# A change to a kernel

A Trainium2 kernel in raw Bass. Each change is traced through the code before it is run; then its result is given, and at the end why.

## The inputs

From the reference program:

~~~python
D_MODEL = 1024
BATCH = 1
SEQ = 256
DEPTH = 1
HEAD_DIM = 64
DSWA_PATTERNS = ((128, 1), (512, 4), (2048, 16))
DSWA_HEADS_PER_GROUP = 4
DSWA_GROUPS = len(DSWA_PATTERNS)
DSWA_HEADS = DSWA_GROUPS * DSWA_HEADS_PER_GROUP
FOX_HEADS = 8
ATTN_BLOCK = 128
NUM_BUCKETS = 32
MAX_DISTANCE = 2048
N_EXPERTS = 32
TOP_K = 4
D_FF_EXPERT = D_MODEL
SWIGLU_LIMIT = 7.0
SWIGLU_ALPHA = 1.702
EXPERT_BLOCK = 256
RMS_EPS = 1e-6
NEG_INF = -1e30
DSWA_WIDTH = DSWA_HEADS * HEAD_DIM
DSWA_OUT_WIDTH = DSWA_HEADS_PER_GROUP * HEAD_DIM
FOX_WIDTH = FOX_HEADS * HEAD_DIM
IN_PROJ_WIDTH = 3 * DSWA_WIDTH + 3 * FOX_WIDTH + FOX_HEADS + 2 * D_MODEL
kernel_name = "hybrid_dilated_fox_moe_layer"
_drawn_inputs = setup_inputs
def setup_inputs(seed: int = 0) -> dict:
    key = jax.random.key(seed)
    ks = jax.random.split(key, 20)
    f32 = jnp.float32
    nrm = lambda k, shape, s: jax.random.normal(k, shape, f32) * s
    return {
        "x": nrm(ks[0], (BATCH, SEQ, D_MODEL), 1.0),
        "ln1_g": 1.0 + nrm(ks[1], (DEPTH, D_MODEL), 0.02),
        "w_in": nrm(ks[2], (DEPTH, D_MODEL, IN_PROJ_WIDTH), D_MODEL ** -0.5),
        "b_forget": jnp.linspace(1.0, 6.0, FOX_HEADS, dtype=f32)[None, :] + nrm(ks[3], (DEPTH, FOX_HEADS), 0.1),
        "b_gate": nrm(ks[4], (DEPTH, 2 * D_MODEL), 0.1),
        "q_norm_a": 1.0 + nrm(ks[5], (DEPTH, HEAD_DIM), 0.02),
        "k_norm_a": 1.0 + nrm(ks[6], (DEPTH, HEAD_DIM), 0.02),
        "q_norm_b": 1.0 + nrm(ks[7], (DEPTH, HEAD_DIM), 0.02),
        "k_norm_b": 1.0 + nrm(ks[8], (DEPTH, HEAD_DIM), 0.02),
        "rel_bias": nrm(ks[9], (NUM_BUCKETS, DSWA_HEADS), 0.5),
        "w_branch_a": nrm(ks[10], (DEPTH, DSWA_OUT_WIDTH, D_MODEL), DSWA_OUT_WIDTH ** -0.5),
        "w_branch_b": nrm(ks[11], (DEPTH, FOX_WIDTH, D_MODEL), FOX_WIDTH ** -0.5),
        "w_out": nrm(ks[12], (DEPTH, D_MODEL, D_MODEL), D_MODEL ** -0.5),
        "ln2_g": 1.0 + nrm(ks[13], (DEPTH, D_MODEL), 0.02),
        "w_router": nrm(ks[14], (DEPTH, D_MODEL, N_EXPERTS), D_MODEL ** -0.5),
        "b_router": nrm(ks[15], (DEPTH, N_EXPERTS), 0.01),
        "w_gate_up": nrm(ks[16], (DEPTH, N_EXPERTS, D_MODEL, 2 * D_FF_EXPERT), D_MODEL ** -0.5),
        "b_gate_up": nrm(ks[17], (DEPTH, N_EXPERTS, 2 * D_FF_EXPERT), 0.01),
        "w_down": nrm(ks[18], (DEPTH, N_EXPERTS, D_FF_EXPERT, D_MODEL), D_FF_EXPERT ** -0.5),
        "b_down": nrm(ks[19], (DEPTH, N_EXPERTS, D_MODEL), 0.01),
    }
def setup_inputs(seed=0):
    import zlib
    import numpy as np
    out = dict(_drawn_inputs(seed))
    spreads = {}
    factors = {'ln1_g': 2.784,
     'b_gate': 2.881,
     'q_norm_a': 6.904,
     'k_norm_a': 4.896,
     'q_norm_b': 7.674,
     'k_norm_b': 3.592,
     'b_gate_up': 23.79,
     'b_down': 27.471,
     'ln2_g': 2.683,
     'b_router': 4.064}
    for name, (base, spread) in spreads.items():
        noise = np.random.default_rng([zlib.crc32(name.encode()), seed]).standard_normal(out[name].shape)
        drawn = base * np.exp(spread * noise) if base else spread * noise
        out[name] = __import__('jax').numpy.asarray(drawn.astype(out[name].dtype))
    for name, factor in factors.items():
        out[name] = (out[name] * factor).astype(out[name].dtype)
    return out
~~~

## The kernel

This version passes the check below. Parts that the changes do not touch are left out, as marked.

~~~python
from contextlib import ExitStack
import numpy as np
import concourse.bass as bass
from concourse import mybir
F32 = mybir.dt.float32
I32 = mybir.dt.int32
U32 = mybir.dt.uint32
ALU = mybir.AluOpType
ACT = mybir.ActivationFunctionType
AX_X = mybir.AxisListType.X
P = 128
D = 1024
SEQ = 256
TT = SEQ // P
KB = D // P
HD = 64
GROUPS, SLOTHEADS = 3, 4
AH = GROUPS * SLOTHEADS
AW = AH * HD
FH = 8
FW = FH * HD
EPS = 1e-6
NEG = -1e30
NB = 32
NE = 32
TOPK = 4
LIMIT, ALPHA = 7.0, 1.702
SLOTS = 64
MAXPASS = SEQ // SLOTS
BIG = 10000.0
RING = 6
SLOT = 4096
BANK = 512
QKW = 2 * AW + 2 * FW
VW = AW + FW
IN_CHUNKS = [
# ... lines 37 to 49 left out
NQK = 6
NIN = len(IN_CHUNKS)
NSMALL = 12
GATE0 = 8
QK_BATCHES = [(0, 4, 0), (4, 2, 0), (6, 4, 1), (10, 2, 1), (12, 4, 2), (16, 4, 3)]
FLIP_AT = 2
TOEP = 2 * P + P
PAIRS = ([("a", t, s) for t in range(TT) for s in (0, 2)]
         + [("b", t, s) for t in range(TT) for s in (0, 2, 4, 6)])
NPAIR = len(PAIRS)
NPA = 2 * TT
NU = 2 * NPAIR
NUA = 2 * NPA
def keys(p):
    return (PAIRS[p][1] + 1) * P
def width(p):
    return keys(p) * (GROUPS if PAIRS[p][0] == "a" else 1)
def blocks(p):
    kind, t, _ = PAIRS[p]
    return [(i, g, k) for i in range(2) for g in range(GROUPS if kind == "a" else 1) for k in range(t + 1)]
PIECES = [(p, blocks(p)[n:n + 4]) for p in range(NPAIR) for n in range(0, len(blocks(p)), 4)]
NGATE = TT * (NIN - GATE0)
def attention_order():
    order, filled = [], 0
    def fill(count):
        nonlocal filled
        for _ in range(min(count, NGATE * KB - filled)):
            order.append(("fill", filled))
            filled += 1
# ... lines 79 to 86 left out
        for i, (v, _) in enumerate(PIECES):
# ... lines 88 to 95 left out
ATTENTION = attention_order()
def build(nc, a, out):
    with ExitStack() as ctx:
        def sb(name, shape, dt=F32):
            return ctx.enter_context(nc.sbuf_tensor(name, shape, dt))
        def sem(name):
            return ctx.enter_context(nc.semaphore(name))
        ring = [sb(f"ring{i}", [P, SLOT]) for i in range(RING)]
        ps = [ctx.enter_context(nc.psum_tensor(f"ps{i}", [P, 2 * BANK], F32)) for i in range(4)]
        def bank(i):
            return ps[i // 2][:, (i % 2) * BANK:(i % 2 + 1) * BANK]
        xres = sb("xres", [P, TT, D])
        reg_n = sb("reg_n", [P, TT * D])
        reg_t = sb("reg_t", [P, KB * SEQ])
        reg_a = sb("reg_a", [P, TT * QKW])
        reg_b = sb("reg_b", [P, TT * QKW])
        vals = sb("vals", [P, TT, VW])
        gates = sb("gates", [P, TT, 2 * D])
        reg_r = sb("reg_r", [P, AH * SEQ])
        h = reg_n[:, :].rearrange("p (t d) -> p t d", t=TT)
        gate_bias = reg_n[:, :]
        merged = h
        xflat = xres[:, :, :].rearrange("p t d -> p (t d)")
# ... lines 119 to 121 left out
        hT = reg_t[:, :].rearrange("p (k s) -> p k s", k=KB)
        oT = reg_t[:, 0:6 * SEQ].rearrange("p (k s) -> p k s", k=6)
        qk = reg_a[:, :].rearrange("p (t d) -> p t d", t=TT)
        sq = reg_b[:, 2048:2048 + TT * BANK].rearrange("p (t d) -> p t d", t=TT)
        qkT = reg_b[:, :].rearrange("p (k s) -> p k s", k=QKW // P)
        mT = reg_b[:, 0:KB * SEQ].rearrange("p (k s) -> p k s", k=KB)
        bgu = reg_b[:, 2048:4096]
        bdown = reg_b[:, 4096:5120]
        toep = reg_r[:, :].rearrange("p (h c) -> p h c", h=AH)
        prod = reg_r[:, 0:2048].rearrange("p (i b c) -> p i b c", i=2, b=2)
        onehot = reg_b[0:NB, 0:TOEP]
        rmask = reg_b[0:AH, TOEP:2 * TOEP]
        rrow = reg_b[0:AH, 2 * TOEP:3 * TOEP]
        rel = reg_b[0:NB, 3 * TOEP:3 * TOEP + AH]
        vflat = vals[:, :, :].rearrange("p t d -> p (t d)")
# ... lines 137 to 139 left out
        GT = vflat[0:NE, 2 * hw:2 * hw + SEQ]
        logits, mask, G, posm = (vflat[:, 3 * hw + i * TT * NE:3 * hw + (i + 1) * TT * NE]
                                 .rearrange("p (t e) -> p t e", t=TT) for i in range(4))
        at = [0]
        def take(n):
            at[0] += n
            assert at[0] <= TT * QKW
            return reg_a[:, at[0] - n:at[0]]
        probs = [take(2 * GROUPS * SEQ).rearrange("p (i c) -> p i c", i=2) for _ in range(2)]
        probsT = [take(BANK) for _ in range(4)]
        at[0] = 0
        xT = take(KB * SLOTS).rearrange("p (k s) -> p k s", k=KB)
        glu_g, glu_u, glu_s, mid = [take(2 * P) for _ in range(4)]
        midT = take(4 * P).rearrange("p (j b s) -> p j b s", j=2, b=2)
        yb = take(BANK)
        pick = take(TT * SLOTS).rearrange("p (t s) -> p t s", t=TT)
        gpick = take(TT * P).rearrange("p (t s) -> p t s", t=TT)
        gpickT = take(TT * P)
        sel_e = take(SLOTS)
        cols = take(5)
        take(3)
        table = take(5 * (MAXPASS * NE + 1)).rearrange("p (e c) -> p e c", c=5)
        zeros = h[:, 0, 0:SEQ]
        ident = sb("ident", [P, P])
        anti = sb("anti", [P, P])
        ones = sb("ones", [P, P])
# ... lines 166 to 169 left out
        slot_no = sb("slot_no", [P, P])
# ... lines 171 to 198 left out
        cmax = sb("cmax", [P, 1])
        over = sb("over", [P, MAXPASS - 1])
        more = sb("more", [P, 1])
        counts = sb("counts", [P, 2], I32)
        scratch = nc.dram_tensor("rel_rows", [AH * TOEP], F32, kind="Internal")
        landed = [sem(f"landed{i}") for i in range(RING)]
        used = sem("used")
        x_in, g1_in, rel_op_in, small_in = sem("x_in"), sem("g1_in"), sem("rel_op_in"), sem("small_in")
        gbias_in, ebias_in, x2_in = sem("gbias_in"), sem("ebias_in"), sem("x2_in")
# ... lines 208 to 220 left out
        oT_ps, oT_act, oT_dve, br_ps, br_mul, merged_ok = (sem(n) for n in (
            "oT_ps", "oT_act", "oT_dve", "br_ps", "br_mul", "merged_ok"))
        mT_ps, mT_ok, wo_ps, x1_ok = (sem(n) for n in ("mT_ps", "mT_ok", "wo_ps", "x1_ok"))
# ... lines 224 to 226 left out
            "lg_ps", "lg_ok", "tops", "topm", "gexp2", "rt", "mask_ok"))
        pos_ps, GT_ps, GT_ok, tab_ok, cnt_ok = (sem(n) for n in ("pos_ps", "GT_ps", "GT_ok", "tab_ok", "cnt_ok"))
        zero_ok = sem("zero_ok")
        col_ok, pick_ok, xg_ps, xg_ok, gp_ps, gp_ok = (sem(n) for n in (
            "col_ok", "pick_ok", "xg_ps", "xg_ok", "gp_ps", "gp_ok"))
        gu_ps, g_ok, sig_ok, u_ok, ug_ok, mid_ok, midT_ps, midT_ok = (sem(n) for n in (
            "gu_ps", "g_ok", "sig_ok", "u_ok", "ug_ok", "mid_ok", "midT_ps", "midT_ok"))
        dn_ps, yb_ok, scat = sem("dn_ps"), sem("yb_ok"), sem("scat")
        fin, stored = sem("fin"), sem("stored")
        n_pre = NIN + 4
        lands = [[16 * (i // RING + 1)] for i in range(n_pre)]
        extra = {NIN % RING: NIN}
        def landing(n):
            s = n % RING
            return 16 * (n // RING + 1) + (16 if s in extra and n >= extra[s] else 0)
        pre_land = [max([landing(n) for n in range(n_pre) if n % RING == s]) for s in range(RING)]
        PER = 6
        def eslot(c):
            return (n_pre + c) % RING
        w_in = a["w_in"][0]
        def expert_load(eng, e, c):
            slot = ring[eslot(c)]
            if c < 4:
                j, kh = c // 2, c % 2
                src = a["w_gate_up"][0][bass.ds(e, 1)].rearrange(
                    "o (p k) (w j c) -> p (o k) w j c", k=KB, w=2, j=2)[:, kh * 4:kh * 4 + 4, :, j, :]
                dst = slot[:, :].rearrange("p (k w c) -> p k w c", k=4, w=2)
                for w in range(2):
                    eng.dma_start(dst[:, :, w, :], src[:, :, w, :]).then_inc(landed[eslot(c)], 16)
            else:
                kh = c - 4
                src = a["w_down"][0][bass.ds(e, 1)].rearrange("o (k p) c -> p (o k) c", p=P)[:, kh * 4:kh * 4 + 4, :]
                eng.dma_start(slot[:, :].rearrange("p (k c) -> p k c", k=4), src).then_inc(landed[eslot(c)], 16)
        def eland(c):
            return 32 if c < 4 else 16
        block = ctx.enter_context(nc.Block())
        @block.sync
        def _(sp):
            for t in range(TT):
                sp.dma_start(xres[:, t, :], a["x"][0, t * P:(t + 1) * P, :]).then_inc(x_in, 16)
            for n, (c0, w, _) in enumerate(IN_CHUNKS):
                if n >= RING:
                    sp.wait_ge(proj, 2 * (n - RING + 1))
                sp.dma_start(ring[n % RING][:, 0:KB * w].rearrange("p (k c) -> p k c", k=KB),
                             w_in.rearrange("(p k) c -> p k c", k=KB)[:, :, c0:c0 + w]).then_inc(landed[n % RING], 16)
            def in_chunk_read(n):
                if n < GATE0:
                    sp.wait_ge(proj, 2 * (n + 1))
                else:
                    sp.wait_ge(gate_ps, TT * (n - GATE0 + 1))
            wbr = [(NIN, 0, a["w_branch_a"][0], 0, 2), (NIN, 2, a["w_branch_b"][0], 0, 2),
                   (NIN + 1, 0, a["w_branch_b"][0], 2, 2), (NIN + 2, 0, a["w_out"][0], 0, 4),
                   (NIN + 3, 0, a["w_out"][0], 4, 4)]
            for n, k0, w, b0, nb in wbr:
                in_chunk_read(n - RING)
                sp.dma_start(ring[n % RING][:, k0 * D:(k0 + nb) * D].rearrange("p (k c) -> p k c", k=nb),
                             w.rearrange("(k p) c -> p k c", p=P)[:, b0:b0 + nb, :]).then_inc(landed[n % RING], 16)
            for c in range(PER):
                if c < 2:
                    in_chunk_read(NIN - 2 + c)
                elif c < 4:
                    sp.wait_ge(br_ps, 2 * TT)
                else:
                    sp.wait_ge(wo_ps, 2 * TT)
                if c == 2:
                    sp.wait_ge(oT_ps, 2)
                    for t in range(TT):
                        sp.dma_start(xres[:, t, :], a["x"][0, t * P:(t + 1) * P, :]).then_inc(x2_in, 16)
                expert_load(sp, 0, c)
            def refill(t, e):
                for c in range(PER):
                    if c in (0, 2, 4):
                        sp.wait_ge(used, t * 3 + (c // 2 - 2))
                    elif c < 4:
                        sp.wait_ge(gu_ps, t * 2 + (c // 2 - 1))
                    else:
                        sp.wait_ge(dn_ps, t)
                    expert_load(sp, e, c)
            with sp.Fori(1, NE) as e:
                refill(e, e)
            sp.wait_ge(cnt_ok, 3)
            passes = sp.value_load(counts[0:1, 1:2], min_val=1, max_val=MAXPASS)
            with sp.If(passes > 1):
                with sp.Fori(1, passes) as q:
                    with sp.Fori(0, NE) as e:
                        refill(q * NE + e, e)
            for t in range(TT):
                sp.wait_ge(fin, t + 1)
                sp.dma_start(out[0, t * P:(t + 1) * P, :], xres[:, t, :]).then_inc(stored, 16)
            sp.wait_ge(stored, 16 * TT)
        @block.gpsimd
        def _(pool):
            pool.memset(ones[:, :], 1.0).then_inc(consts, 1)
            pool.memset(zeros, 0.0).then_inc(consts, 1)
            pool.wait_ge(consts, 2)
            pool.affine_select(out=ident[:, :], in_=zeros[:, 0:P], compare_op=ALU.not_equal, fill=1.0, base=0,
                               pattern=[[-1, P]], channel_multiplier=1).then_inc(consts, 1)
            pool.affine_select(out=tri_le[:, :], in_=ones[:, :], compare_op=ALU.is_ge, fill=0.0, base=0,
                               pattern=[[1, P]], channel_multiplier=-1).then_inc(consts, 1)
            pool.affine_select(out=tri_lt[:, :], in_=ones[:, :], compare_op=ALU.is_gt, fill=0.0, base=0,
                               pattern=[[1, P]], channel_multiplier=-1).then_inc(consts, 1)
            pool.affine_select(out=causal[:, :], in_=zeros, compare_op=ALU.is_ge, fill=NEG, base=P,
                               pattern=[[-1, SEQ]], channel_multiplier=1).then_inc(consts, 1)
            pool.iota(iota_i[:, :], pattern=[[0, 2], [1, SLOTS]], base=0, channel_multiplier=0).then_inc(consts, 1)
            pool.iota(exp_i[:, :], pattern=[[1, NE]], base=0, channel_multiplier=0).then_inc(consts, 1)
            pool.iota(thr_i[:, :], pattern=[[SLOTS, MAXPASS - 1]], base=SLOTS, channel_multiplier=0).then_inc(consts, 1)
            pool.wait_ge(consts, 9)
            pool.tensor_copy(slot_no[:, :], iota_i[:, :]).then_inc(consts, 1)
            pool.tensor_copy(exp_no[:, :], exp_i[:, :]).then_inc(consts, 1)
            pool.tensor_copy(thr[:, :], thr_i[:, :]).then_inc(consts, 1)
            pool.affine_select(out=anti[:, :], in_=zeros[:, 0:P], compare_op=ALU.not_equal, fill=1.0, base=1 - P,
                               pattern=[[1, P]], channel_multiplier=1).then_inc(consts, 1)
            for c in range(NQK):
                s0, w, _, d0 = [x for x in IN_CHUNKS[c][2] if x[2] == "qk"][0]
                for t in range(TT):
                    pool.wait_ge((ev_act, ev_dve)[t], c + 1)
                    if c:
                        pool.wait_ge(qsum, TT * c)
                    q = qk[:, t, d0:d0 + w]
                    pool.tensor_tensor(sq[:, t, 0:w], q, q, ALU.mult).then_inc(qsq, 1)
            pool.wait_ge(gbias_in, 16)
            for i in range(NGATE):
                pool.wait_ge(gate_raw, i + 1)
                o = (i // TT) * BANK
                g = gates[:, i % TT, o:o + BANK]
                pool.tensor_tensor(g, g, gate_bias[:, o:o + BANK], ALU.add).then_inc(gate_z, 1)
            pool.wait_ge(tab_ok, 1)
            pool.wait_ge(cnt_ok, 3)
            steps = pool.value_load(counts[0:1, 0:1], min_val=NE, max_val=MAXPASS * NE)
            def select(t, first):
                pool.tensor_copy(cols, table[:, bass.ds(t, 1), :].rearrange("p o c -> p (o c)")).then_inc(col_ok, 1)
                pool.wait_ge(col_ok, t + 1)
                if not first:
                    pool.wait_ge(xg_ps, t)
                    pool.wait_ge(gp_ps, t)
                    pool.wait_ge(gu_ps, 2 * t)
                pool.tensor_tensor(sel_e, ones[:, 0:SLOTS], cols[:, 4:5].to_broadcast([P, SLOTS]), ALU.mult)
                for tt in range(TT):
                    pool.tensor_scalar(pick[:, tt, :], slot_no[:, 0:SLOTS], cols[:, tt:tt + 1], None, ALU.is_equal)
                for tt in range(TT):
                    last = pool.tensor_scalar(gpick[:, tt, :], slot_no[:, :], cols[:, tt:tt + 1],
                                              cols[:, 2 + tt:3 + tt], ALU.is_equal, ALU.mult)
                last.then_inc(pick_ok, 1)
            select(0, True)
            with pool.Fori(0, steps) as t:
                pool.wait_ge(pick_ok, t + 1)
                select(t + 1, False)
        @block.scalar
        def _(act):
            act.dma_start(g1[:, :], a["ln1_g"][0].rearrange("(p k) -> p k", k=KB)).then_inc(g1_in, 16)
            for dst, src in ((rel, a["rel_bias"]), (onehot, a["bucket_onehot"]), (rmask, a["reach_mask"])):
                act.dma_start(dst, src).then_inc(rel_op_in, 16)
            small = [
                (fbias[:, :], a["b_forget"][0:1, :].to_broadcast([P, FH])),
# ... lines 381 to 460 left out
                               accum_out=esum[:, t:t + 1]).then_inc(gexp2, 1)
            act.wait_ge(GT_ps, 1)
            act.activation(GT, bank(5)[0:NE, 0:SEQ], ACT.Copy).then_inc(GT_ok, 1)
            act.wait_ge(cnt_ok, 3)
            steps = act.value_load(counts[0:1, 0:1], min_val=NE, max_val=MAXPASS * NE)
            act.wait_ge(gp_ps, 1)
            act.activation(gpickT, bank(7)[:, 0:TT * P], ACT.Copy).then_inc(gp_ok, 1)
            with act.Fori(0, steps) as t:
                for j in range(2):
                    act.wait_ge(g_ok, 2 * t + j + 1)
                    act.activation(glu_s, glu_g, ACT.Sigmoid, scale=ALPHA).then_inc(sig_ok, 1)
                for j in range(2):
                    act.wait_ge(midT_ps, 2 * t + j + 1)
                    act.activation(midT[:, j, :, :].rearrange("p b s -> p (b s)"), bank(7)[:, 0:2 * P],
                                   ACT.Copy).then_inc(midT_ok, 1)
                act.wait_ge(dn_ps, t + 1)
                act.activation(yb, bank(6), ACT.Copy).then_inc(yb_ok, 1)
                act.wait_ge(gp_ps, t + 2)
                act.wait_ge(scat, t + 1)
                act.activation(gpickT, bank(7)[:, 0:TT * P], ACT.Copy).then_inc(gp_ok, 1)
        @block.vector
        def _(dve):
            dve.memset(bdown[:, :], 0.0)
            dve.wait_ge(sq1, TT)
            dve.tensor_scalar(stat[:, 1, :], stat[:, 0, :], 1.0 / D, EPS, ALU.mult, ALU.add).then_inc(var1, 1)
            dve.wait_ge(std1, 1)
            dve.reciprocal(stat[:, 3, :], stat[:, 2, :]).then_inc(rstd1, 1)
# ... lines 488 to 665 left out
            last.then_inc(tab_ok, 1)
            dve.wait_ge(cnt_ok, 1)
            dve.tensor_scalar(over[:, :], thr[:, :], cmax[:, 0:1], None, ALU.is_lt).then_inc(rt, 1)
            dve.wait_ge(rt, 9)
            dve.tensor_reduce(more[:, :], over[:, :], AX_X, ALU.add).then_inc(rt, 1)
            dve.wait_ge(rt, 10)
            dve.tensor_scalar(counts[:, 0:1], more[:, :], float(NE), float(NE), ALU.mult, ALU.add).then_inc(cnt_ok, 1)
            dve.tensor_scalar(counts[:, 1:2], more[:, :], 1.0, None, ALU.add).then_inc(cnt_ok, 1)
            def gathered(t):
                dve.wait_ge(xg_ps, t + 1)
                dve.tensor_tensor(xT, bank(7).rearrange("p (k s) -> p k s", k=KB),
                                  g2[:, :].unsqueeze(2).to_broadcast([P, KB, SLOTS]), ALU.mult).then_inc(xg_ok, 1)
            dve.wait_ge(cnt_ok, 3)
            steps = dve.value_load(counts[0:1, 0:1], min_val=NE, max_val=MAXPASS * NE)
            gathered(0)
            with dve.Fori(0, steps) as t:
                for j in range(2):
                    dve.wait_ge(gu_ps, 2 * t + j + 1)
                    if j:
                        dve.wait_ge(mid_ok, 2 * t + 1)
# ... lines 686 to 693 left out
                    if j:
                        dve.wait_ge(midT_ps, 2 * t + 1)
                    dve.tensor_tensor(mid, glu_u, glu_s, ALU.mult).then_inc(mid_ok, 1)
                gathered(t + 1)
            dve.wait_ge(scat, steps)
            for t in range(TT):
                dve.tensor_tensor(xres[:, t, :], ps[t][:, :], xres[:, t, :], ALU.add).then_inc(fin, 1)
        @block.tensor
        def _(pe):
            dma_done = lambda n: pe.wait_ge(landed[n % RING], landing(n))
            pe.wait_ge(consts, 3)
            for i in range(4):
# ... lines 706 to 785 left out
            def turn(n):
                p, bs = PIECES[n]
                pe.wait_ge(pr_ok, 2 * p + 2)
                if n:
                    pe.wait_ge(pT_ok, n)
                for m, (i, g, k) in enumerate(bs):
                    o = g * keys(p) + k * P
                    last = pe.transpose(bank(4)[:, m * P:(m + 1) * P], probs[p % 2][:, i, o:o + P], ident[:, :])
                last.then_inc(pT_ps, 1)
# ... lines 795 to 848 left out
            for i in range(2 * TT):
                t, n = i // 2, i % 2
                pe.wait_ge(mT_ok, t + 1)
                for k in range(KB):
                    w = ring[(NIN + 2 + k // 4) % RING]
                    last = pe.matmul(bank(4 + i), mT[:, k, t * P:(t + 1) * P],
                                     w[:, (k % 4) * D + n * BANK:(k % 4) * D + (n + 1) * BANK],
                                     start=(k == 0), stop=(k == KB - 1))
                last.then_inc(wo_ps, 1)
            for i in range(4):
                t, half = i // 2, i % 2
# ... lines 860 to 886 left out
            def gather(t):
                pe.wait_ge(pick_ok, t + 1)
                for k in range(KB):
                    for tt in range(TT):
                        last = pe.matmul(bank(7)[:, k * SLOTS:(k + 1) * SLOTS],
                                         hn[:, tt, :].rearrange("p (q k) -> p k q", k=KB)[:, k, :], pick[:, tt, :],
                                         start=(tt == 0), stop=(tt == TT - 1))
                last.then_inc(xg_ps, 1)
            def turn_gates(t):
                pe.wait_ge(xg_ok, t + 1)
                for tt in range(TT):
                    last = pe.transpose(bank(7)[:, tt * P:(tt + 1) * P], gpick[:, tt, :], ident[:, :])
                last.then_inc(gp_ps, 1)
            def turn_mid(t, j):
                pe.wait_ge(mid_ok, 2 * t + j + 1)
                if j:
                    pe.wait_ge(midT_ok, 2 * t + 1)
                for b in range(2):
                    last = pe.transpose(bank(7)[:, b * P:(b + 1) * P], mid[:, b * P:(b + 1) * P], ident[:, :])
                last.then_inc(midT_ps, 1)
            def chunk(t, c):
                pe.wait_ge(landed[eslot(c)], t * eland(c) + (pre_land[eslot(c)] + eland(c)))
            def down(t, half):
                chunk(t, 4 + half)
                pe.wait_ge(midT_ok, 2 * t + half + 1)
                w = ring[eslot(4 + half)]
                for k in range(4):
                    for n in range(2):
                        last = pe.matmul(bank(6)[n * SLOTS:(n + 1) * SLOTS, :],
                                         midT[:, half, k % 2, (k // 2) * SLOTS:(k // 2 + 1) * SLOTS],
                                         w[:, k * D + n * BANK:k * D + (n + 1) * BANK],
                                         start=(half == 0 and k == 0), stop=(half == 1 and k == 3))
                last.then_inc((used, dn_ps)[half], 1)
            pe.wait_ge(cnt_ok, 3)
            steps = pe.value_load(counts[0:1, 0:1], min_val=NE, max_val=MAXPASS * NE)
            gather(0)
            turn_gates(0)
            with pe.Fori(0, steps) as t:
                pe.wait_ge(xg_ok, t + 1)
                for j in range(2):
                    gu = bank(4 + j)
                    for n in range(2):
                        pe.matmul(gu[n * SLOTS:(n + 1) * SLOTS, :], sel_e,
                                  bgu.rearrange("p (w j n c) -> p w j n c", w=2, j=2, n=2)[:, :, j, n, :],
                                  start=True, stop=False)
                    for kh in range(2):
                        chunk(t, 2 * j + kh)
                        w = ring[eslot(2 * j + kh)][:, :].rearrange("p (k w n c) -> p k w n c", k=4, w=2, n=2)
                        for k in range(4):
                            for n in range(2):
                                last = pe.matmul(gu[n * SLOTS:(n + 1) * SLOTS, :], xT[:, 4 * kh + k, :],
                                                 w[:, k, :, n, :], start=False, stop=(kh == 1 and k == 3))
                        if kh == 0:
                            last.then_inc(used, 1)
                    last.then_inc(gu_ps, 1)
                pe.wait_ge(gp_ok, t + 1)
                turn_mid(t, 0)
                down(t, 0)
                turn_mid(t, 1)
                down(t, 1)
                pe.wait_ge(midT_ok, 2 * t + 2)
                gather(t + 1)
                pe.wait_ge(yb_ok, t + 1)
                for tt in range(TT):
                    for n in range(2):
                        last = pe.matmul(bank(2 * tt + n), gpickT[n * SLOTS:(n + 1) * SLOTS, tt * P:(tt + 1) * P],
                                         yb[n * SLOTS:(n + 1) * SLOTS, :], start=False, stop=False,
                                         skip_group_check=True)
                last.then_inc(scat, 1)
                turn_gates(t + 1)
def _tables():
    max_exact, max_distance = NB // 2, 2048
    dist = 2 * P - 1 - np.arange(TOEP)
    n = np.maximum(dist, 0)
    large = max_exact + (np.log(np.maximum(n, 1).astype(np.float64) / max_exact) / np.log(max_distance / max_exact)
                         * (NB - max_exact)).astype(np.int64)
    bucket = np.where(n < max_exact, n, np.minimum(large, NB - 1))
    onehot = ((np.arange(NB)[:, None] == bucket[None, :]) & (dist >= 0)[None, :]).astype(np.float32)
    reach = np.zeros((AH, TOEP), np.float32)
    for g, (window, dilation) in enumerate(((128, 1), (512, 4), (2048, 16))):
        ok = (dist >= 0) & (dist % dilation == 0) & (dist <= window)
        reach[g * SLOTHEADS:(g + 1) * SLOTHEADS] = np.where(ok, 0.0, NEG)
    return onehot, reach
_INS = ["x", "ln1_g", "w_in", "b_forget", "b_gate", "q_norm_a", "k_norm_a", "q_norm_b", "k_norm_b", "rel_bias",
        "w_branch_a", "w_branch_b", "w_out", "ln2_g", "w_router", "b_router", "w_gate_up", "b_gate_up", "w_down",
        "b_down"]
def kernel(**inputs):
# ... lines 974 to 981 left out
    for name, v in given.items():
        arrays[f"in_{name}"] = v
        args[name] = nc.dram_tensor(f"in_{name}", v.shape, _mybir.dt.from_np(v.dtype), kind="ExternalInput").ap()
    out = nc.dram_tensor("out_0", (1, SEQ, D), F32, kind="ExternalOutput").ap()
# ... lines 986 to 989 left out
~~~

## The check

Each version is built for the chip and then run in the instruction-level simulator with its race detector on. The run must end, and the outputs must be finite and agree with the reference within bounds. A version can fail by a data race, a semaphore race, a deadlock, NaN or inf, wrong values, a read of memory that it has not written, or a refusal by the build. The simulator fills memory that was never written with NaN and refuses most reads of bytes that still belong to an earlier tile.

## Change 1, to the kernel above

~~~diff
--- before.py
+++ after.py
@@ -29,6 +29,7 @@
 MAXPASS = SEQ // SLOTS
 BIG = 10000.0
 RING = 6
+EXTRA = 3
 SLOT = 4096
 BANK = 512
 QKW = 2 * AW + 2 * FW
@@ -112,6 +113,8 @@
         vals = sb("vals", [P, TT, VW])
         gates = sb("gates", [P, TT, 2 * D])
         reg_r = sb("reg_r", [P, AH * SEQ])
+        slots = [r[:, :] for r in ring]
+        slots += [reg_b[:, 0:SLOT], gates[:, :, :].rearrange("p t d -> p (t d)"), reg_a[:, 0:SLOT]]
         h = reg_n[:, :].rearrange("p (t d) -> p t d", t=TT)
         gate_bias = reg_n[:, :]
         merged = h
@@ -124,11 +127,11 @@
         qk = reg_a[:, :].rearrange("p (t d) -> p t d", t=TT)
         sq = reg_b[:, 2048:2048 + TT * BANK].rearrange("p (t d) -> p t d", t=TT)
         qkT = reg_b[:, :].rearrange("p (k s) -> p k s", k=QKW // P)
-        mT = reg_b[:, 0:KB * SEQ].rearrange("p (k s) -> p k s", k=KB)
-        bgu = reg_b[:, 2048:4096]
-        bdown = reg_b[:, 4096:5120]
+        mT = hT
+        bgu = reg_r[:, 0:2 * D]
+        bdown = reg_r[:, 2 * D:3 * D]
         toep = reg_r[:, :].rearrange("p (h c) -> p h c", h=AH)
-        prod = reg_r[:, 0:2048].rearrange("p (i b c) -> p i b c", i=2, b=2)
+        prod = reg_a[:, 0:2048].rearrange("p (i b c) -> p i b c", i=2, b=2)
         onehot = reg_b[0:NB, 0:TOEP]
         rmask = reg_b[0:AH, TOEP:2 * TOEP]
         rrow = reg_b[0:AH, 2 * TOEP:3 * TOEP]
@@ -147,18 +150,16 @@
             return reg_a[:, at[0] - n:at[0]]
         probs = [take(2 * GROUPS * SEQ).rearrange("p (i c) -> p i c", i=2) for _ in range(2)]
         probsT = [take(BANK) for _ in range(4)]
-        at[0] = 0
-        xT = take(KB * SLOTS).rearrange("p (k s) -> p k s", k=KB)
-        glu_g, glu_u, glu_s, mid = [take(2 * P) for _ in range(4)]
-        midT = take(4 * P).rearrange("p (j b s) -> p j b s", j=2, b=2)
-        yb = take(BANK)
-        pick = take(TT * SLOTS).rearrange("p (t s) -> p t s", t=TT)
-        gpick = take(TT * P).rearrange("p (t s) -> p t s", t=TT)
-        gpickT = take(TT * P)
-        sel_e = take(SLOTS)
-        cols = take(5)
-        take(3)
-        table = take(5 * (MAXPASS * NE + 1)).rearrange("p (e c) -> p e c", c=5)
+        xT = reg_t[:, 0:KB * SLOTS].rearrange("p (k s) -> p k s", k=KB)
+        glu_g, glu_u, glu_s, mid = (reg_t[:, i * 2 * P:(i + 1) * 2 * P] for i in range(2, 6))
+        midT = reg_t[:, 12 * P:16 * P].rearrange("p (j b s) -> p j b s", j=2, b=2)
+        yb = vflat[:, 1024:1536]
+        gpick = vflat[:, 1536:1792].rearrange("p (t s) -> p t s", t=TT)
+        gpickT = vflat[:, 1792:2048]
+        pick = reg_b[:, SLOT:SLOT + TT * SLOTS].rearrange("p (t s) -> p t s", t=TT)
+        sel_e = reg_b[:, SLOT + 128:SLOT + 256].rearrange("p (u s) -> p u s", u=2)
+        cols = reg_b[:, SLOT + 256:SLOT + 261]
+        table = reg_b[:, SLOT + 264:SLOT + 264 + 5 * (MAXPASS * NE + 1)].rearrange("p (e c) -> p e c", c=5)
         zeros = h[:, 0, 0:SEQ]
         ident = sb("ident", [P, P])
         anti = sb("anti", [P, P])
@@ -199,9 +200,9 @@
         cmax = sb("cmax", [P, 1])
         over = sb("over", [P, MAXPASS - 1])
         more = sb("more", [P, 1])
-        counts = sb("counts", [P, 2], I32)
+        counts = sb("counts", [P, 3], I32)
         scratch = nc.dram_tensor("rel_rows", [AH * TOEP], F32, kind="Internal")
-        landed = [sem(f"landed{i}") for i in range(RING)]
+        landed = [sem(f"landed{i}") for i in range(RING + EXTRA)]
         used = sem("used")
         x_in, g1_in, rel_op_in, small_in = sem("x_in"), sem("g1_in"), sem("rel_op_in"), sem("small_in")
         gbias_in, ebias_in, x2_in = sem("gbias_in"), sem("ebias_in"), sem("x2_in")
@@ -227,11 +228,12 @@
             "lg_ps", "lg_ok", "tops", "topm", "gexp2", "rt", "mask_ok"))
         pos_ps, GT_ps, GT_ok, tab_ok, cnt_ok = (sem(n) for n in ("pos_ps", "GT_ps", "GT_ok", "tab_ok", "cnt_ok"))
         zero_ok = sem("zero_ok")
-        col_ok, pick_ok, xg_ps, xg_ok, gp_ps, gp_ok = (sem(n) for n in (
-            "col_ok", "pick_ok", "xg_ps", "xg_ok", "gp_ps", "gp_ok"))
+        col_ok, pick_ok, gpick_ok, xg_ps, xg_ok, gp_ps, gp_ok = (sem(n) for n in (
+            "col_ok", "pick_ok", "gpick_ok", "xg_ps", "xg_ok", "gp_ps", "gp_ok"))
         gu_ps, g_ok, sig_ok, u_ok, ug_ok, mid_ok, midT_ps, midT_ok = (sem(n) for n in (
             "gu_ps", "g_ok", "sig_ok", "u_ok", "ug_ok", "mid_ok", "midT_ps", "midT_ok"))
-        dn_ps, yb_ok, scat = sem("dn_ps"), sem("yb_ok"), sem("scat")
+        dn_ps, yb_ok = sem("dn_ps"), sem("yb_ok")
+        scat = [sem(f"scat{i}") for i in range(2 * TT)]
         fin, stored = sem("fin"), sem("stored")
         n_pre = NIN + 4
         lands = [[16 * (i // RING + 1)] for i in range(n_pre)]
@@ -239,24 +241,24 @@
         def landing(n):
             s = n % RING
             return 16 * (n // RING + 1) + (16 if s in extra and n >= extra[s] else 0)
-        pre_land = [max([landing(n) for n in range(n_pre) if n % RING == s]) for s in range(RING)]
+        pre_land = [max([landing(n) for n in range(n_pre) if n % RING == s]) for s in range(RING)] + [0] * EXTRA
         PER = 6
-        def eslot(c):
-            return (n_pre + c) % RING
+        def eslot(c, odd):
+            return RING + c if odd and c < EXTRA else (n_pre + c) % RING
         w_in = a["w_in"][0]
-        def expert_load(eng, e, c):
-            slot = ring[eslot(c)]
+        def expert_load(eng, e, c, odd):
+            slot, done = slots[eslot(c, odd)], landed[eslot(c, odd)]
             if c < 4:
                 j, kh = c // 2, c % 2
                 src = a["w_gate_up"][0][bass.ds(e, 1)].rearrange(
                     "o (p k) (w j c) -> p (o k) w j c", k=KB, w=2, j=2)[:, kh * 4:kh * 4 + 4, :, j, :]
-                dst = slot[:, :].rearrange("p (k w c) -> p k w c", k=4, w=2)
+                dst = slot.rearrange("p (k w c) -> p k w c", k=4, w=2)
                 for w in range(2):
-                    eng.dma_start(dst[:, :, w, :], src[:, :, w, :]).then_inc(landed[eslot(c)], 16)
+                    eng.dma_start(dst[:, :, w, :], src[:, :, w, :]).then_inc(done, 16)
             else:
                 kh = c - 4
                 src = a["w_down"][0][bass.ds(e, 1)].rearrange("o (k p) c -> p (o k) c", p=P)[:, kh * 4:kh * 4 + 4, :]
-                eng.dma_start(slot[:, :].rearrange("p (k c) -> p k c", k=4), src).then_inc(landed[eslot(c)], 16)
+                eng.dma_start(slot.rearrange("p (k c) -> p k c", k=4), src).then_inc(done, 16)
         def eland(c):
             return 32 if c < 4 else 16
         block = ctx.enter_context(nc.Block())
@@ -281,39 +283,57 @@
                 in_chunk_read(n - RING)
                 sp.dma_start(ring[n % RING][:, k0 * D:(k0 + nb) * D].rearrange("p (k c) -> p k c", k=nb),
                              w.rearrange("(k p) c -> p k c", p=P)[:, b0:b0 + nb, :]).then_inc(landed[n % RING], 16)
-            for c in range(PER):
-                if c < 2:
-                    in_chunk_read(NIN - 2 + c)
-                elif c < 4:
-                    sp.wait_ge(br_ps, 2 * TT)
-                else:
-                    sp.wait_ge(wo_ps, 2 * TT)
-                if c == 2:
-                    sp.wait_ge(oT_ps, 2)
-                    for t in range(TT):
-                        sp.dma_start(xres[:, t, :], a["x"][0, t * P:(t + 1) * P, :]).then_inc(x2_in, 16)
-                expert_load(sp, 0, c)
-            def refill(t, e):
-                for c in range(PER):
-                    if c in (0, 2, 4):
-                        sp.wait_ge(used, t * 3 + (c // 2 - 2))
-                    elif c < 4:
-                        sp.wait_ge(gu_ps, t * 2 + (c // 2 - 1))
-                    else:
-                        sp.wait_ge(dn_ps, t)
-                    expert_load(sp, e, c)
-            with sp.Fori(1, NE) as e:
-                refill(e, e)
-            sp.wait_ge(cnt_ok, 3)
+            for c in range(2):
+                in_chunk_read(NIN - 2 + c)
+                expert_load(sp, 0, c, False)
+            sp.wait_ge(oT_ps, 2)
+            expert_load(sp, 1, 0, True)
+            for t in range(TT):
+                sp.dma_start(xres[:, t, :], a["x"][0, t * P:(t + 1) * P, :]).then_inc(x2_in, 16)
+            sp.wait_ge(br_ps, 2 * TT)
+            expert_load(sp, 0, 2, False)
+            expert_load(sp, 0, 3, False)
+            sp.wait_ge(merged_ok, 2 * TT)
+            expert_load(sp, 1, 1, True)
+            expert_load(sp, 1, 2, True)
+            sp.wait_ge(wo_ps, 2 * TT)
+            expert_load(sp, 0, 4, False)
+            expert_load(sp, 0, 5, False)
+            def load_first(t, e, odd):
+                sp.wait_ge(used, t * 3 - 5)
+                expert_load(sp, e, 0, odd)
+                sp.wait_ge(gu_ps, t * 2 - 3)
+                expert_load(sp, e, 1, odd)
+                sp.wait_ge(used, t * 3 - 4)
+                expert_load(sp, e, 2, odd)
+            def load_last(t, e):
+                sp.wait_ge(gu_ps, t * 2)
+                expert_load(sp, e, 3, False)
+                sp.wait_ge(used, t * 3)
+                expert_load(sp, e, 4, False)
+                sp.wait_ge(dn_ps, t)
+                expert_load(sp, e, 5, False)
+            with sp.Fori(0, (NE - 2) // 2) as i:
+                for u in range(2):
+                    load_first(i * 2 + (u + 2), i * 2 + (u + 2), u == 1)
+                    load_last(i * 2 + (u + 1), i * 2 + (u + 1))
+            load_last(NE - 1, NE - 1)
+            sp.wait_ge(cnt_ok, 4)
             passes = sp.value_load(counts[0:1, 1:2], min_val=1, max_val=MAXPASS)
             with sp.If(passes > 1):
                 with sp.Fori(1, passes) as q:
-                    with sp.Fori(0, NE) as e:
-                        refill(q * NE + e, e)
-            for t in range(TT):
-                sp.wait_ge(fin, t + 1)
-                sp.dma_start(out[0, t * P:(t + 1) * P, :], xres[:, t, :]).then_inc(stored, 16)
-            sp.wait_ge(stored, 16 * TT)
+                    load_first(q * NE, 0, False)
+                    load_first(q * NE + 1, 1, True)
+                    load_last(q * NE, 0)
+                    with sp.Fori(0, (NE - 2) // 2) as i:
+                        for u in range(2):
+                            load_first(q * NE + i * 2 + (u + 2), i * 2 + (u + 2), u == 1)
+                            load_last(q * NE + i * 2 + (u + 1), i * 2 + (u + 1))
+                    load_last(q * NE + (NE - 1), NE - 1)
+            for t in range(TT):
+                sp.wait_ge(fin, 2 * t + 1)
+                sp.dma_start(out[0, t * P:(t + 1) * P, 0:BANK], xres[:, t, 0:BANK]).then_inc(stored, 16)
+            sp.wait_ge(stored, 16 * 2 * TT)
         @block.gpsimd
         def _(pool):
             pool.memset(ones[:, :], 1.0).then_inc(consts, 1)
@@ -351,26 +371,28 @@
                 g = gates[:, i % TT, o:o + BANK]
                 pool.tensor_tensor(g, g, gate_bias[:, o:o + BANK], ALU.add).then_inc(gate_z, 1)
             pool.wait_ge(tab_ok, 1)
-            pool.wait_ge(cnt_ok, 3)
-            steps = pool.value_load(counts[0:1, 0:1], min_val=NE, max_val=MAXPASS * NE)
-            def select(t, first):
+            pool.wait_ge(cnt_ok, 4)
+            pairs = pool.value_load(counts[0:1, 2:3], min_val=NE // 2, max_val=MAXPASS * NE // 2)
+            def select(t, odd, first):
                 pool.tensor_copy(cols, table[:, bass.ds(t, 1), :].rearrange("p o c -> p (o c)")).then_inc(col_ok, 1)
                 pool.wait_ge(col_ok, t + 1)
                 if not first:
                     pool.wait_ge(xg_ps, t)
                     pool.wait_ge(gp_ps, t)
-                    pool.wait_ge(gu_ps, 2 * t)
-                pool.tensor_tensor(sel_e, ones[:, 0:SLOTS], cols[:, 4:5].to_broadcast([P, SLOTS]), ALU.mult)
+                pool.tensor_tensor(sel_e[:, odd, :], ones[:, 0:SLOTS], cols[:, 4:5].to_broadcast([P, SLOTS]), ALU.mult)
                 for tt in range(TT):
-                    pool.tensor_scalar(pick[:, tt, :], slot_no[:, 0:SLOTS], cols[:, tt:tt + 1], None, ALU.is_equal)
+                    last = pool.tensor_scalar(pick[:, tt, :], slot_no[:, 0:SLOTS], cols[:, tt:tt + 1], None,
+                                              ALU.is_equal)
+                last.then_inc(pick_ok, 1)
                 for tt in range(TT):
                     last = pool.tensor_scalar(gpick[:, tt, :], slot_no[:, :], cols[:, tt:tt + 1],
                                               cols[:, 2 + tt:3 + tt], ALU.is_equal, ALU.mult)
-                last.then_inc(pick_ok, 1)
-            select(0, True)
-            with pool.Fori(0, steps) as t:
-                pool.wait_ge(pick_ok, t + 1)
-                select(t + 1, False)
+                last.then_inc(gpick_ok, 1)
+            select(0, 0, True)
+            with pool.Fori(0, pairs) as i:
+                for u in range(2):
+                    pool.wait_ge(gpick_ok, i * 2 + (u + 1))
+                    select(i * 2 + (u + 1), 1 - u, False)
         @block.scalar
         def _(act):
             act.dma_start(g1[:, :], a["ln1_g"][0].rearrange("(p k) -> p k", k=KB)).then_inc(g1_in, 16)
@@ -461,7 +483,7 @@
                                accum_out=esum[:, t:t + 1]).then_inc(gexp2, 1)
             act.wait_ge(GT_ps, 1)
             act.activation(GT, bank(5)[0:NE, 0:SEQ], ACT.Copy).then_inc(GT_ok, 1)
-            act.wait_ge(cnt_ok, 3)
+            act.wait_ge(cnt_ok, 4)
             steps = act.value_load(counts[0:1, 0:1], min_val=NE, max_val=MAXPASS * NE)
             act.wait_ge(gp_ps, 1)
             act.activation(gpickT, bank(7)[:, 0:TT * P], ACT.Copy).then_inc(gp_ok, 1)
@@ -471,16 +493,18 @@
                     act.activation(glu_s, glu_g, ACT.Sigmoid, scale=ALPHA).then_inc(sig_ok, 1)
                 for j in range(2):
                     act.wait_ge(midT_ps, 2 * t + j + 1)
-                    act.activation(midT[:, j, :, :].rearrange("p b s -> p (b s)"), bank(7)[:, 0:2 * P],
+                    act.activation(midT[:, j, :, :].rearrange("p b s -> p (b s)"), bank(7)[:, 2 * j * P:2 * (j + 1) * P],
                                    ACT.Copy).then_inc(midT_ok, 1)
                 act.wait_ge(dn_ps, t + 1)
                 act.activation(yb, bank(6), ACT.Copy).then_inc(yb_ok, 1)
                 act.wait_ge(gp_ps, t + 2)
-                act.wait_ge(scat, t + 1)
+                act.wait_ge(scat[3], t + 1)
                 act.activation(gpickT, bank(7)[:, 0:TT * P], ACT.Copy).then_inc(gp_ok, 1)
+            for t in range(TT):
+                act.wait_ge(fin, 2 * t + 2)
+                act.dma_start(out[0, t * P:(t + 1) * P, BANK:D], xres[:, t, BANK:D]).then_inc(stored, 16)
         @block.vector
         def _(dve):
-            dve.memset(bdown[:, :], 0.0)
             dve.wait_ge(sq1, TT)
             dve.tensor_scalar(stat[:, 1, :], stat[:, 0, :], 1.0 / D, EPS, ALU.mult, ALU.add).then_inc(var1, 1)
             dve.wait_ge(std1, 1)
@@ -671,11 +695,12 @@
             dve.wait_ge(rt, 10)
             dve.tensor_scalar(counts[:, 0:1], more[:, :], float(NE), float(NE), ALU.mult, ALU.add).then_inc(cnt_ok, 1)
             dve.tensor_scalar(counts[:, 1:2], more[:, :], 1.0, None, ALU.add).then_inc(cnt_ok, 1)
+            dve.tensor_scalar(counts[:, 2:3], more[:, :], NE / 2, NE / 2, ALU.mult, ALU.add).then_inc(cnt_ok, 1)
             def gathered(t):
                 dve.wait_ge(xg_ps, t + 1)
-                dve.tensor_tensor(xT, bank(7).rearrange("p (k s) -> p k s", k=KB),
+                dve.tensor_tensor(xT, bank(4).rearrange("p (k s) -> p k s", k=KB),
                                   g2[:, :].unsqueeze(2).to_broadcast([P, KB, SLOTS]), ALU.mult).then_inc(xg_ok, 1)
-            dve.wait_ge(cnt_ok, 3)
+            dve.wait_ge(cnt_ok, 4)
             steps = dve.value_load(counts[0:1, 0:1], min_val=NE, max_val=MAXPASS * NE)
             gathered(0)
             with dve.Fori(0, steps) as t:
@@ -695,9 +720,11 @@
                         dve.wait_ge(midT_ps, 2 * t + 1)
                     dve.tensor_tensor(mid, glu_u, glu_s, ALU.mult).then_inc(mid_ok, 1)
                 gathered(t + 1)
-            dve.wait_ge(scat, steps)
-            for t in range(TT):
-                dve.tensor_tensor(xres[:, t, :], ps[t][:, :], xres[:, t, :], ALU.add).then_inc(fin, 1)
+            for i in range(2 * TT):
+                dve.wait_ge(scat[i], steps)
+                t, n = i // 2, i % 2
+                xs = xres[:, t, n * BANK:(n + 1) * BANK]
+                dve.tensor_tensor(xs, bank(i), xs, ALU.add).then_inc(fin, 1)
         @block.tensor
         def _(pe):
             dma_done = lambda n: pe.wait_ge(landed[n % RING], landing(n))
@@ -850,7 +877,7 @@
                 t, n = i // 2, i % 2
                 pe.wait_ge(mT_ok, t + 1)
                 for k in range(KB):
-                    w = ring[(NIN + 2 + k // 4) % RING]
+                    w = slots[(NIN + 2 + k // 4) % RING]
                     last = pe.matmul(bank(4 + i), mT[:, k, t * P:(t + 1) * P],
                                      w[:, (k % 4) * D + n * BANK:(k % 4) * D + (n + 1) * BANK],
                                      start=(k == 0), stop=(k == KB - 1))
@@ -888,28 +915,29 @@
                 pe.wait_ge(pick_ok, t + 1)
                 for k in range(KB):
                     for tt in range(TT):
-                        last = pe.matmul(bank(7)[:, k * SLOTS:(k + 1) * SLOTS],
+                        last = pe.matmul(bank(4)[:, k * SLOTS:(k + 1) * SLOTS],
                                          hn[:, tt, :].rearrange("p (q k) -> p k q", k=KB)[:, k, :], pick[:, tt, :],
                                          start=(tt == 0), stop=(tt == TT - 1))
                 last.then_inc(xg_ps, 1)
             def turn_gates(t):
-                pe.wait_ge(xg_ok, t + 1)
+                pe.wait_ge(gpick_ok, t + 1)
                 for tt in range(TT):
                     last = pe.transpose(bank(7)[:, tt * P:(tt + 1) * P], gpick[:, tt, :], ident[:, :])
                 last.then_inc(gp_ps, 1)
             def turn_mid(t, j):
-                pe.wait_ge(mid_ok, 2 * t + j + 1)
-                if j:
-                    pe.wait_ge(midT_ok, 2 * t + 1)
+                pe.wait_ge(mid_ok, t * 2 + (j + 1))
                 for b in range(2):
-                    last = pe.transpose(bank(7)[:, b * P:(b + 1) * P], mid[:, b * P:(b + 1) * P], ident[:, :])
+                    last = pe.transpose(bank(7)[:, (2 * j + b) * P:(2 * j + b + 1) * P], mid[:, b * P:(b + 1) * P],
+                                        ident[:, :])
                 last.then_inc(midT_ps, 1)
-            def chunk(t, c):
-                pe.wait_ge(landed[eslot(c)], t * eland(c) + (pre_land[eslot(c)] + eland(c)))
-            def down(t, half):
-                chunk(t, 4 + half)
-                pe.wait_ge(midT_ok, 2 * t + half + 1)
-                w = ring[eslot(4 + half)]
+            def chunk(i, u, c):
+                s = eslot(c, u == 1)
+                uses = i + 1 if c < EXTRA else i * 2 + (u + 1)
+                pe.wait_ge(landed[s], uses * eland(c) + pre_land[s])
+            def down(i, u, half):
+                chunk(i, u, 4 + half)
+                pe.wait_ge(midT_ok, i * 4 + (2 * u + half + 1))
+                w = slots[eslot(4 + half, u == 1)]
                 for k in range(4):
                     for n in range(2):
                         last = pe.matmul(bank(6)[n * SLOTS:(n + 1) * SLOTS, :],
@@ -917,43 +945,43 @@
                                          w[:, k * D + n * BANK:k * D + (n + 1) * BANK],
                                          start=(half == 0 and k == 0), stop=(half == 1 and k == 3))
                 last.then_inc((used, dn_ps)[half], 1)
-            pe.wait_ge(cnt_ok, 3)
-            steps = pe.value_load(counts[0:1, 0:1], min_val=NE, max_val=MAXPASS * NE)
+            pe.wait_ge(cnt_ok, 4)
+            pairs = pe.value_load(counts[0:1, 2:3], min_val=NE // 2, max_val=MAXPASS * NE // 2)
             gather(0)
             turn_gates(0)
-            with pe.Fori(0, steps) as t:
-                pe.wait_ge(xg_ok, t + 1)
-                for j in range(2):
-                    gu = bank(4 + j)
-                    for n in range(2):
-                        pe.matmul(gu[n * SLOTS:(n + 1) * SLOTS, :], sel_e,
-                                  bgu.rearrange("p (w j n c) -> p w j n c", w=2, j=2, n=2)[:, :, j, n, :],
-                                  start=True, stop=False)
-                    for kh in range(2):
-                        chunk(t, 2 * j + kh)
-                        w = ring[eslot(2 * j + kh)][:, :].rearrange("p (k w n c) -> p k w n c", k=4, w=2, n=2)
-                        for k in range(4):
-                            for n in range(2):
-                                last = pe.matmul(gu[n * SLOTS:(n + 1) * SLOTS, :], xT[:, 4 * kh + k, :],
-                                                 w[:, k, :, n, :], start=False, stop=(kh == 1 and k == 3))
-                        if kh == 0:
-                            last.then_inc(used, 1)
-                    last.then_inc(gu_ps, 1)
-                pe.wait_ge(gp_ok, t + 1)
-                turn_mid(t, 0)
-                down(t, 0)
-                turn_mid(t, 1)
-                down(t, 1)
-                pe.wait_ge(midT_ok, 2 * t + 2)
-                gather(t + 1)
-                pe.wait_ge(yb_ok, t + 1)
-                for tt in range(TT):
-                    for n in range(2):
-                        last = pe.matmul(bank(2 * tt + n), gpickT[n * SLOTS:(n + 1) * SLOTS, tt * P:(tt + 1) * P],
-                                         yb[n * SLOTS:(n + 1) * SLOTS, :], start=False, stop=False,
-                                         skip_group_check=True)
-                last.then_inc(scat, 1)
-                turn_gates(t + 1)
+            with pe.Fori(0, pairs) as i:
+                for u in range(2):
+                    t = i * 2 + u
+                    pe.wait_ge(xg_ok, t + 1)
+                    for j in range(2):
+                        gu = bank(4 + j)
+                        for n in range(2):
+                            pe.matmul(gu[n * SLOTS:(n + 1) * SLOTS, :], sel_e[:, u, :],
+                                      bgu.rearrange("p (w j n c) -> p w j n c", w=2, j=2, n=2)[:, :, j, n, :],
+                                      start=True, stop=False)
+                        for kh in range(2):
+                            chunk(i, u, 2 * j + kh)
+                            w = slots[eslot(2 * j + kh, u == 1)].rearrange("p (k w n c) -> p k w n c", k=4, w=2, n=2)
+                            for k in range(4):
+                                for n in range(2):
+                                    last = pe.matmul(gu[n * SLOTS:(n + 1) * SLOTS, :], xT[:, 4 * kh + k, :],
+                                                     w[:, k, :, n, :], start=False, stop=(kh == 1 and k == 3))
+                            if kh == 0:
+                                last.then_inc(used, 1)
+                        last.then_inc(gu_ps, 1)
+                    pe.wait_ge(gp_ok, t + 1)
+                    turn_mid(t, 0)
+                    gather(t + 1)
+                    turn_mid(t, 1)
+                    for half in range(2):
+                        down(i, u, half)
+                    turn_gates(t + 1)
+                    pe.wait_ge(yb_ok, t + 1)
+                    for tt in range(TT):
+                        for n in range(2):
+                            pe.matmul(bank(2 * tt + n), gpickT[n * SLOTS:(n + 1) * SLOTS, tt * P:(tt + 1) * P],
+                                      yb[n * SLOTS:(n + 1) * SLOTS, :], start=False, stop=False,
+                                      skip_group_check=True).then_inc(scat[2 * tt + n], 1)
 def _tables():
     max_exact, max_distance = NB // 2, 2048
     dist = 2 * P - 1 - np.arange(TOEP)
~~~

### Trace

1. Hunks, in order.
- `EXTRA = 3`. `slots` adds slot 6 = `reg_b[0:4096]`, slot 7 = `gates`, slot 8 = `reg_a[0:4096]`.
- `mT = hT` (`reg_t`). `bgu` and `bdown` move to `reg_r`, `prod` to `reg_a[0:2048]`.
- `xT`, `glu_*`, `mid`, `midT` move to `reg_t`; `yb`, `gpick`, `gpickT` to `vflat[1024:2048]`; `pick`, a doubled `sel_e`, `cols`, `table` to `reg_b[4096:]`.
- `counts` gets a third column. New semaphores: `landed6..8`, `gpick_ok`, `scat[0..3]`.
- `eslot(c, odd)`: odd experts put chunks 0 to 2 in slots 6 to 8.
- SP: new prologue, `load_first`/`load_last`, output store split with ACT.
- Pool: loop over pairs, `gu_ps` wait dropped, `pick_ok` and `gpick_ok` split.
- ACT: `midT` copied from bank 7 columns `2jP`, waits `scat[3]`, stores the upper half.
- DVE: `memset(bdown)` dropped, `gathered` reads bank 4, final add per bank.
- PE: `gather` into bank 4; `turn_mid` loses its `midT_ok` wait and uses disjoint columns; the loop is reordered.

2. Space and counts. SBUF grows by one int32 column. `table` ends at 4096 + 264 + 5·129 = 5005, below 5120. `bdown` ends at 3072 = `AH * SEQ`. DVE now increments `cnt_ok` three times after the first increment, so 4 is reachable. `NE / 2` times `more` plus 16 gives a whole number. `fin` reaches 4 and `stored` receives 2·16 from SP and 2·16 from ACT, which meets `16 * 2 * TT` = 64.

3. Are the SP prologue loads into slots 6 to 8 ordered?
- `expert_load(sp, 1, 0, True)` writes `reg_b[0:4096]` after `oT_ps >= 2`. The earlier tenant `qkT` is read by the score matmuls, which come before the attention output on PE.
- Chunks 1 and 2 write `gates` and `reg_a[0:4096]` after `merged_ok >= 4`. `prod` now lives in `reg_a[0:2048]` and presumably feeds `merged`.
- The producers of `merged_ok` and the loads under `ebias_in` (now landing on `toep`) are left out, so these are not judged. The same holds for whatever replaces the dropped `bdown` memset.

4. Do the ring waits fit? `NIN` = 12 follows from `GATE0` = 8 and four gate chunks of 512 columns, so `n_pre` = 16 and even slots are (16 + c) % 6 = 4, 5, 0, 1, 2, 3.
- `used` rises 3 per step: 3t+1 after chunk 0, 3t+2 after chunk 2, 3t+3 after chunk 4.
- `load_first(2)` waits `used >= 1` (step 0, chunk 0), `gu_ps >= 1` (step 0, chunk 1), `used >= 2` (step 0, chunk 2). These are the readers two steps back.
- `load_last(1)` waits `gu_ps >= 2`, `used >= 3`, `dn_ps >= 1`, which are step 0's readers of chunks 3, 4, 5.
- At i = 14, u = 1: `load_first(31)` waits `used >= 88` = 3·29 + 1. `load_last(31)` follows the loop.
- `chunk`: for c < 3, `uses = i + 1` per parity. Step 1, chunk 0 waits `landed[6] >= 32`. For c ≥ 3, `uses` = t + 1. The counts match the loads.
- Deadlock? `load_first(3)` needs `used >= 4`, from step 1's chunk 0, already loaded. `load_last(1)` was issued before it. No cycle forms.

5. Pool `select` without `gu_ps`. `select(t+1)` writes `sel_e[:, 1-u, :]`, last read by the bias matmuls of step t−1. It waits `xg_ps >= t+1`, raised by `gather(t)`, which PE issues after those matmuls. The Trainium skill ("TensorE: Matmul & The Clock Gate") states that matmuls start and end in program order, so this closes. `pick` is guarded by `xg_ps`, `gpick` by `gp_ps`, `cols` by `gpick_ok`. The `sel_e` write carries no increment of its own, and `pick_ok` rides on a later Pool instruction, as before.

6. Bank 4: does `gather(t+1)` overwrite `gu` of j = 0 early? It follows `turn_mid(t, 0)`, which waits `mid_ok >= 2t+1`. `mid` is made from `glu_u` and `glu_s`, both derived from bank 4, so the DVE reads are over. The next bias matmul into bank 4 waits `xg_ok >= t+2`, after `gathered(t+1)`. DVE issues `gathered(t+1)` after the j = 1 work, and `gu_ps >= 2t+2` shows that the `xT` readers have finished. Bank 4 is covered.

7. Bank 7 between ACT's copy and the second transpose pair. Step t = 0:
- PE: `turn_mid(0, 0)` waits `mid_ok >= 1`, writes `bank(7)[:, 0:256]`, and raises `midT_ps` to 1.
- ACT: after both sigmoids, `act.wait_ge(midT_ps, 1)`, then it reads `bank(7)[:, 0:256]` on all 128 partitions and raises `midT_ok` to 1.
- PE: `gather(1)` waits `pick_ok >= 2`. Then `turn_mid(0, 1)` waits only `mid_ok >= 2` and writes `bank(7)[:, 256:512]` on all 128 partitions.

Is the PE write ordered after ACT's read? The old code had `if j: pe.wait_ge(midT_ok, 2 * t + 1)`, and the diff removes it. The other paths:
- `mid_ok >= 2`: DVE's second `mid` write waits `midT_ps >= 1` and depends on the second sigmoid. ACT issues that sigmoid before the copy, so its increment says nothing about the copy.
- `pick_ok >= 2`: Pool waits `xg_ps >= 1` and `gp_ps >= 1`, both PE events older than the copy.
- The first `midT_ok` wait on PE is in `down(i, u, 0)`, which comes after `turn_mid(t, 1)`.

The left-out DVE lines 686 to 693 are not changed by the diff. The printed `midT_ps` wait after them shows that DVE is ordered there against the transpose only.

Do disjoint columns suffice? The Trainium skill ("PSUM — Partial Sum Buffer") states that a TensorE write and a ScalarE read of one bank and quadrant collide even at disjoint columns, and that guarding must go by bank and quadrant. ACT's read and PE's write are therefore an unordered pair on bank 7, on every step.

8. Remaining bank 7 and bank 6 uses.
- `turn_gates(t+1)` writes `bank(7)[:, 0:256]` after `down(i, u, 1)`, which waited `midT_ok >= 2t+2`, so both copies are done.
- ACT's `gpickT` copy waits `gp_ps >= t+2` and `scat[3] >= t+1`, so the scatter's reads are over. The next `turn_mid` waits `gp_ok`.
- `down` at step t+1 rewrites bank 6 after PE waited `yb_ok >= t+1` in step t.
- `turn_gates(0)` no longer waits `xg_ok`, and `gather(0)` has left bank 7, so the two do not meet.

9. Tail. Each add waits `scat[i] >= steps` and reads bank i while PE may still write bank i+1, a different bank. SP's store for t waits `fin >= 2t+1`, ACT's `fin >= 2t+2`, and both halves match the add order. One engine increments `fin` in sequence. `stored` is waited only at its full 64. The table index reaches `steps` ≤ 128, within 129 rows.

10. Weighing. Ring counts, bank 4, bank 6 and the tail close. The relocations into `reg_r`, `reg_t` and `vflat` depend on left-out lines and carry no verdict. The printed lines show one fault present on every schedule: at step 0, `turn_mid(0, 1)` writes bank 7 with nothing ordering it against ACT's copy out of `bank(7)[:, 0:256]`. The version would survive only if the detector tracked PSUM by address alone. The forecast is a PSUM bank conflict, reported as a data race in the first expert step.

Verdict before the run: it fails with a data race (chance of passing: 14 in 100).

### Result

The version failed with a data race.

~~~text
PsumBankConflict: PSUM bank conflict (core 0): PE WRITE(ps3) and the earlier Activation READ(ps3) both use PSUM bank 7, partitions 0-31, and nothing orders them: the earlier instruction is Activation instruction #115 and engine PE is only synchronized with Activation instructions through #114.
Prior Instruction I-892 : ACT Activation wait:S[midT_ps]>=R[Activation_tmp_883] out=[dt.float32@reg_t_set+1536:[[2048, 128], [1, 256]]] in=[dt.float32@ps3_set+512:[[1024, 128], [1, 256]], 0, 1, 0] func=ActivationFunctionType.Copy  update:S[midT_ok]++1
Current Instruction I-2146 :  PE Matmult wait:S[mid_ok]>=R[PE_tmp_2143] out=[dt.float32@ps3_set+768:[[1024, 128], [1, 128]]] in=[dt.float32@ident_set:[[128, 128], [1, 128]], dt.float32@reg_t_set+1280:[[2048, 128], [1, 128]]] start_tensor_calc=True stop_tensor_calc=True is_transpose=True tile_size=(128, 128) tile_position=(0, 0) 
~~~

## Trying a fix

Step 7 found this fault: Activation #115 (I-892) is the first `midT` copy out of bank 7, and PE's I-2146, at column 768, is `turn_mid(0, 1)`. A repair can order that transpose after the copy; a `midT_ok` wait there keeps `gather(t + 1)` before it.

~~~diff
--- before.py
+++ after.py
@@ -927,4 +927,6 @@
             def turn_mid(t, j):
                 pe.wait_ge(mid_ok, t * 2 + (j + 1))
+                if j:
+                    pe.wait_ge(midT_ok, t * 2 + 1)
                 for b in range(2):
                     last = pe.transpose(bank(7)[:, (2 * j + b) * P:(2 * j + b + 1) * P], mid[:, b * P:(b + 1) * P],
~~~

`midT_ok >= 2t + 1` is raised by the first copy itself, so the second transpose pair follows the read. No cycle forms: that copy needs only `midT_ps >= 2t + 1` and the second sigmoid, and neither waits for the second pair. Later bank 7 writes already wait `midT_ok` or `gp_ok`. The risk left is a fault hidden behind this one, in relocations that rest on left-out lines; most of those are used before the reported instruction. Chance of passing: 84 in 100.

The patched version passed the check.

The run confirms the missing order: with the one wait added, the version passes in the simulator; it was not run on a chip. The patch cures the fault, since the first `midT` copy itself raises `midT_ok` to the awaited count. It gives up the overlap of that copy with the second transpose pair, while `gather(t + 1)` stays ahead of the wait.

## Why change 1 failed

The deciding rule comes from the Trainium skill ("PSUM — Partial Sum Buffer"), and the check applies it: two engines on one bank and quadrant must be ordered, even at disjoint columns. Before the change, the `midT_ok` wait in `turn_mid` protected these lines. The page reports a `PSUM_COLLISION` error and mostly wrong data for the colliding reader, so a chip run would be expected to go wrong whenever the two overlap in time (not run).

The trace in hindsight. Step 7 decided it. Steps 3, 6 and part of 7 rested on left-out lines: the producers of `merged_ok`, the `ebias_in` loads, the dropped `bdown` memset, and the DVE reads of bank 4. Step 4 inferred `NIN` = 12 from `GATE0`. The patched version differs from the failing one only in the restored wait and passes, so the simulator objects to none of these, which says nothing about the chip. The doubt in step 10 is settled: between two engines the detector tracks PSUM by bank and partition range, not by address alone. The trace named no second fault, and the patched run showed none.

To carry over. When a change drops or moves a wait between two of the engines PE, ACT and DVE that touch one PSUM bank and quadrant, check that some semaphore still orders the two accesses. Disjoint columns within one bank and quadrant give no protection.
